# A change to a kernel

A Trainium2 kernel in Tile for eight cores. Each change is traced through the code before it is run; then its result is given, and at the end why.

## The inputs

From the reference program:

~~~python
D_MODEL = 1024
BATCH = 1
SEQ = 1024
DEPTH = 1
MIX_WIDTH = D_MODEL
HEAD_DIM = 64
NSA_HEADS = 8
NSA_KV_GROUPS = 2
HEADS_PER_GROUP = NSA_HEADS // NSA_KV_GROUPS
NSA_WIDTH = NSA_HEADS * HEAD_DIM
KV_WIDTH = NSA_KV_GROUPS * HEAD_DIM
CONV_WIDTH = MIX_WIDTH - NSA_WIDTH
CONV_GROUPS = CONV_WIDTH // HEAD_DIM
CONV_K = 3
CMP_STRIDE = 16
CMP_BLOCK = 2 * CMP_STRIDE
CMP_HIDDEN = 128
SLC_BLOCK = 64
SLC_TOPK = 8
WINDOW = 256
Q_BLOCK = 64
FORCE_BONUS = 1.0e4
N_BUCKETS = 32
MAX_DISTANCE = 128
MEM_HEADS = 4
MEM_HEAD_DIM = 64
MEM_WIDTH = MEM_HEADS * MEM_HEAD_DIM
MEM_LEN = 256
FFN_HIDDEN = -(-8 * D_MODEL // (3 * 256)) * 256
RMS_EPS = 1e-6
NEG_INF = -1e30
IN_SIZES = (NSA_WIDTH,) + (KV_WIDTH,) * 6 + (3 * NSA_HEADS,) + (CONV_WIDTH,) * 3
IN_WIDTH = sum(IN_SIZES)
IN_SPLITS = tuple(int(s) for s in np.cumsum(IN_SIZES)[:-1])
kernel_name = "hymba_nsa_shortconv_hybrid"
_drawn_inputs = setup_float32
def setup_float32(seed: int = 0) -> dict:
    key = jax.random.key(0)
    ks = jax.random.split(key, 24)
    f32 = jnp.float32
    nrm = lambda k, shape, fan_in: jax.random.normal(k, shape, f32) * fan_in ** -0.5
    gain = lambda k, shape: 1.0 + 0.05 * jax.random.normal(k, shape, f32)
    return {
        "x": jax.random.normal(ks[0], (BATCH, SEQ, D_MODEL), f32),
        "mem": jax.random.normal(ks[1], (BATCH, MEM_LEN, D_MODEL), f32),
        "rel_bias": 0.3 * jax.random.normal(ks[2], (NSA_HEADS, N_BUCKETS), f32),
        "norms": gain(ks[3], (DEPTH, 6, D_MODEL)),
        "mem_norm": gain(ks[4], (DEPTH, D_MODEL)),
        "gn_nsa": gain(ks[5], (DEPTH, NSA_WIDTH)),
        "gn_conv": gain(ks[6], (DEPTH, CONV_WIDTH)),
        "w_in": nrm(ks[7], (DEPTH, D_MODEL, IN_WIDTH), D_MODEL),
        "w_out": nrm(ks[8], (DEPTH, MIX_WIDTH, D_MODEL), MIX_WIDTH),
        "cmp_pe": 0.1 * jax.random.normal(ks[9], (DEPTH, CMP_BLOCK, HEAD_DIM), f32),
        "cmp_k_w1": nrm(ks[10], (DEPTH, CMP_BLOCK * HEAD_DIM, CMP_HIDDEN), CMP_BLOCK * HEAD_DIM),
        "cmp_k_w2": nrm(ks[11], (DEPTH, CMP_HIDDEN, HEAD_DIM), CMP_HIDDEN),
        "cmp_v_w1": nrm(ks[12], (DEPTH, CMP_BLOCK * HEAD_DIM, CMP_HIDDEN), CMP_BLOCK * HEAD_DIM),
        "cmp_v_w2": nrm(ks[13], (DEPTH, CMP_HIDDEN, HEAD_DIM), CMP_HIDDEN),
        "conv_w": nrm(ks[14], (DEPTH, CONV_K, CONV_WIDTH), CONV_K),
        "mem_wq": nrm(ks[15], (DEPTH, D_MODEL, MEM_WIDTH), D_MODEL),
        "mem_wkv": nrm(ks[16], (DEPTH, D_MODEL, 2 * MEM_WIDTH), D_MODEL),
        "mem_wo": nrm(ks[17], (DEPTH, MEM_WIDTH, D_MODEL), MEM_WIDTH),
        "ffn_wg": nrm(ks[18], (DEPTH, D_MODEL, FFN_HIDDEN), D_MODEL),
        "ffn_wu": nrm(ks[19], (DEPTH, D_MODEL, FFN_HIDDEN), D_MODEL),
        "ffn_wd": nrm(ks[20], (DEPTH, FFN_HIDDEN, D_MODEL), FFN_HIDDEN),
    }
def setup_float32(seed=0):
    import zlib
    import numpy as np
    out = dict(_drawn_inputs(seed))
    spreads = {}
    factors = {}
    for name, (base, spread) in spreads.items():
        noise = np.random.default_rng([zlib.crc32(name.encode()), seed]).standard_normal(out[name].shape)
        drawn = base * np.exp(spread * noise) if base else spread * noise
        out[name] = __import__('jax').numpy.asarray(drawn.astype(out[name].dtype))
    for name, factor in factors.items():
        out[name] = (out[name] * factor).astype(out[name].dtype)
    return out
def setup_inputs():
    return {k: jnp.asarray(v).astype(jnp.bfloat16) for k, v in setup_float32(0).items()}
~~~

## The kernel

This version passes the check below. Parts that the changes do not touch are left out, as marked.

~~~python
import math
import numpy as np
import ml_dtypes
import concourse.bass as bass
from concourse import mybir
from concourse.libnrt import PhysicalAddress, physical_to_logical_core_id
from concourse.replica_groups import get_dma_mask_from_physical
BF = mybir.dt.bfloat16
F32 = mybir.dt.float32
ACT = mybir.ActivationFunctionType
ALU = mybir.AluOpType
AX = mybir.AxisListType
NEG = -1e30
NB16 = ml_dtypes.bfloat16
BOFF = 1040
BLEN = 2048
def input_shard_spec():
    return {}
def _bucket(dist):
    n = np.maximum(dist, 0)
    nf = np.maximum(n, 1).astype(np.float32)
    large = 16 + (np.log(nf / np.float32(16)) / np.float32(math.log(128 / 16)) * np.float32(16)).astype(np.int32)
    large = np.minimum(large, 31)
    return np.where(n < 16, n, large)
def _tables():
    ident = np.eye(128, dtype=np.float32)
# ... lines 27 to 42 left out
    q = np.arange(128)
    for pid in range(8):
        for jr in range(16):
            j = jr + 2 * pid - 14
            cur = 14 + (q >= 64)
            valid = (j >= 0) & (jr <= cur)
            forced = (j == 0) | (jr == cur) | (jr == cur - 1)
            inv = np.where(valid, 0.0, NEG)
            tab[pid, :, jr] = np.where(valid, np.where(forced, 1e4, 0.0), NEG)
            tab[pid, :, 16 + jr] = inv
            if 0 <= j < 16:
                ovr[pid, 0:63, jr] = ov[:, j]
                ovr[pid, 64:127, jr] = ov[:, j]
        tab[pid, :, 32] = (128 * pid + q >= 31)
        tab[pid, :, 33] = NEG if pid < 1 else 0.0
        tab[pid, :, 34] = 1.0
        if pid == 0:
            tab[pid, 0:2, 34] = 0.0
        kk = q[:, None]
        qq = q[None, :]
        msk[pid] = np.where(kk <= qq, NEG, 0.0)
        if pid < 2:
            msk[pid] = NEG
    return ident, oh, ind, tab, msk, ovr
def kernel(tc, ins, outs):
    nc = tc.nc
    from contextlib import ExitStack
    es = ExitStack()
    E = mybir.EngineType
    with es:
        with tc.manual_schedule(engines={E.PE, E.Activation, E.DVE, E.SP, E.Pool}):
            x3, ev = _body(tc, nc, ins, outs, es)
        _tail(tc, nc, outs, x3, ev)
def _body(tc, nc, ins, outs, es):
# ... lines 77 to 85 left out
    d_ind = nc.inline_tensor(ind_np.astype(NB16), name="t_ind")
    pid = nc.partition_id()
    V, S, G, T, SY = nc.vector, nc.scalar, nc.gpsimd, nc.tensor, nc.sync
    cst = es.enter_context(tc.sbuf_pool(name="cst", bufs=1))
    wk = es.enter_context(tc.sbuf_pool(name="wk", bufs=2))
    wp = es.enter_context(tc.sbuf_pool(name="wp", bufs=12))
    ps_ctx = tc.psum_pool(name="ps", bufs=2)
    ps = ps_ctx.__enter__()
    dr = es.enter_context(tc.tile_pool(name="dr", bufs=1, space=bass.MemoryType.DRAM))
    def s1(name):
        return ps.tile([128, 512], F32, name=name, tag="s1")
    def s2(name):
        return ps.tile([128, 1024], F32, name=name, tag="s2")
    def so(name):
        return ps.tile([128, 512], F32, name=name, tag="o")
    def sT(name):
        return ps.tile([128, 1024], BF, name=name, tag="s1")
    SYNC = mybir.DependencyInfo(mybir.DependencyClass.Sync, mybir.DependencyReason.DATA)
    def after(a, b):
        tc.add_manual_dep(a.ins, b.ins.name, SYNC, reason="order")
    wq_list = []
    def wdma(out, in_, lag=3):
        d = SY.dma_start(out=out, in_=in_)
        if len(wq_list) >= lag:
            after(d, wq_list[-lag])
        wq_list.append(d)
        return d
    def ct(name, shape, dt=BF, tag=None):
        return cst.tile(shape, dt, name=name, tag=tag or name)
# ... lines 115 to 122 left out
    S.preload_act_table_set("natural_log_exp_and_others")
    SY.dma_start(out=xm[:], in_=x[bass.ds(pid * 128, 128), :])
    SY.dma_start(out=cpk[:], in_=d_pack[bass.ds(pid, 1), :, :].rearrange("a p c -> (a p) c"))
    oh = ct("oh", [33, BLEN], tag="biasP")
    SY.dma_start(out=oh[:], in_=d_oh[:, :])
    mine0 = ct("mine0", [128, 2, 2, 128], tag="mine0")
    for v, nm in enumerate(("cmp_k_w1", "cmp_v_w1")):
        SY.dma_start(out=mine0[:, v], in_=ins[nm][0, bass.ds(pid * 256, 256), :].rearrange("(c p) h -> p c h", p=128))
    xh = ct("xh", [18, 1024], tag="C")
    S.dma_start(out=xh[0:2, :], in_=x[bass.ds((pid * 128 + 1022) % 1024, 2), :])
    S.dma_start(out=xh[2:18, :], in_=x[bass.ds((pid * 128 + 128) % 1024, 16), :])
    colsA = ct("colsA", [48, 128])
    S.dma_start(out=colsA[:], in_=ins["norms"][0].rearrange("r (k p) -> (r k) p", p=128))
    rbT = ct("rbT", [33, 8])
    G.memset(rbT[32:33, :], 1.0)
    G.dma_start(out=rbT[0:32, :], in_=ins["rel_bias"].rearrange("h b -> b h"), allow_slow_non_contiguous=True)
    colsP = ct("colsP", [16, 128])
    G.dma_start(out=colsP[:], in_=ins["cmp_pe"][0].rearrange("(c r) d -> c (r d)", r=2))
    colsB = ct("colsB", [28, 128])
    w_in = ins["w_in"][0].rearrange("(k p) c -> p k c", p=128)
    def wt(shape, name):
        return wp.tile(shape, BF, name=name, tag="w")
    wkvA = wt([128, 8, 256], "wkvA")
    dA = SY.dma_start(out=wkvA[:], in_=w_in[:, :, 512:768])
    wkvh = []
    cw1 = wt([128, 8, 512], "cw1")
    every1 = ct("every1", [128, 15, 512], tag="ev")
    every2 = ct("every2", [64, 8, 32])
    every3 = ct("everym", [128, 8, 128])
    cc_ctx = tc.collective(replica_groups=[list(range(8))], shared_outs=[cw1[:], every1[:, 7:15, :], every2[:], every3[:]], sems=5)
    cc = cc_ctx.__enter__()
    cc.remote_dma_broadcast_einops(cw1[:], mine0.rearrange("p v c h -> p (v c h)"), remote_sem=cc.sems[3], repeat="R p f -> S p R f")
    G.dma_start(out=colsB[0:8, :], in_=ins["mem_norm"][0].rearrange("(k p) -> k p", p=128))
    G.dma_start(out=colsB[8:12, :], in_=ins["gn_nsa"][0].rearrange("(k p) -> k p", p=128))
    G.dma_start(out=colsB[12:16, :], in_=ins["gn_conv"][0].rearrange("(k p) -> k p", p=128))
    G.dma_start(out=colsB[16:28, :], in_=ins["conv_w"][0].rearrange("r (k p) -> (r k) p", p=128))
    cw2 = ct("cw2", [128, 2, 64])
    G.dma_start(out=cw2[:, 0, :], in_=ins["cmp_k_w2"][0])
    G.dma_start(out=cw2[:, 1, :], in_=ins["cmp_v_w2"][0])
    mrow = ct("mrow", [32, 1024], tag="vsel")
    G.dma_start(out=mrow[:], in_=ins["mem"][0, bass.ds(pid * 32, 32), :])
    kaug = ct("kaug", [80, 2, 8, 128])
    V.memset(every1[:, 0:7, :].bitcast(mybir.dt.uint32), 0)
    rhsC = ct("rhsC", [128, 2, 128])
    V.memset(rhsC[:], 0.0)
    wz = ct("wz", [128, 512])
    V.memset(wz[:], 0.0)
    def warm(ap, n):
        for _ in range(n):
            T.matmul(ap, lhsT=wz[:, 0:128], rhs=wz[:], start=True, stop=True, skip_group_check=True)
    eps = ct("eps", [128, 1], F32)
    V.memset(eps[:], 1e-6)
    ones = ct("ones", [128, 1])
    V.memset(ones[:], 1.0)
    pwz = so("pwz")
    warm(pwz[:], 5)
    kvP = ct("kvP", [128, 2, 3, 72])
    V.memset(kvP[:, :, 2, :], 0.0)
    junk = ct("junk", [128, 1024])
    mss = ct("mss", [128, 1], F32)
    junk2 = ct("junk2", [128, 512])
    def mean_sq(name, src, W, P=128):
        ss = ct(name, [128, 2], F32)
        H = src.shape[1] // 2
        S.activation(junk[0:P, 0:H], src[:, 0:H], ACT.Square, scale=1.0 / math.sqrt(W), accum_out=ss[0:P, 0:1])
        V.scalar_tensor_tensor(junk2[0:P, 0:H], src[:, H:2 * H], 1.0 / W, src[:, H:2 * H], ALU.mult, ALU.mult, accum_out=ss[0:P, 1:2])
        V.tensor_scalar(ss[0:P, 1:2], ss[0:P, 1:2], 1e-6, None, ALU.add)
        return ss
    def rs_of(name, ss, P=128, a=0):
        r = ct(name, [128, 1], F32)
        t = ct(name + "t", [128, 1], F32)
        S.activation(t[0:P], ss[0:P, a:a + 1], ACT.Ln, bias=ss[0:P, 1 - a:2 - a])
        S.activation(r[0:P], t[0:P], ACT.Exp, scale=-0.5)
        return r, t
    bsb = ct("bsb", [8, BLEN], tag="H")
    pb01 = s2("pb01")
    for i in range(2):
        T.matmul(pb01[0:8, i * 512:i * 512 + 512], lhsT=rbT[:], rhs=oh[:, i * 512:(i + 1) * 512], start=True, stop=True)
    pb2, pb3 = so("pb2"), so("pb3")
    for i, t in ((2, pb2), (3, pb3)):
        T.matmul(t[0:8, 0:512], lhsT=rbT[:], rhs=oh[:, i * 512:(i + 1) * 512], start=True, stop=True)
    rx, _ = rs_of("rx", mean_sq("ssx", xm, 1024))
    xn = ct("xn", [128, 1024], tag="A")
    V.tensor_scalar(xn[:], xm[:], rx[:], None, ALU.mult)
    ssh = mean_sq("ssh", xh[0:18, :], 1024, 18)
    S.copy(bsb[:, 0:1024], pb01[0:8, :])
    rh, _ = rs_of("rh", ssh, 18)
    colsT = ct("colsT", [128, 96], F32)
# ... lines 211 to 223 left out
    for k in range(5, 8):
        S.activation(xT[:, k, 2:130], pxb[:, (k - 5) * 128:(k - 4) * 128], ACT.Copy, scale=colsT[:, k:k + 1])
    S.copy(bsb[:, 1024:1536], pb2[0:8, :])
    S.copy(bsb[:, 1536:2048], pb3[0:8, :])
    pxh = sT("pxh")
    pxhv = pxh[:, 0:144].rearrange("p (k c) -> p k c", k=8)
# ... lines 230 to 237 left out
    pcs = [s2("pc0"), sT("pc1").bitcast(F32)]
    warm(pcs[0][:, 512:1024], 2)
    for v in range(2):
        pcv = pcs[v][:, 0:144].rearrange("p (g c) -> p g c", g=2)
        for k in range(8):
            for g in range(2):
                for par in range(2):
                    c = v * 128 + g * 64
                    T.matmul(pcv[par * 64:par * 64 + 64, g, :], lhsT=wkvA[:, k, c:c + 64],
                             rhs=xT[:, k, 2 + par:146:2], start=(k == 0 and g == 0), stop=(k == 7), skip_group_check=True)
        V.tensor_copy(kvP[:, v, 0:2, :], pcv)
    wq = wt([128, 8, 512], "wq")
    dbias = dr.tile([8, BLEN], BF, name="dbias")
# ... lines 251 to 255 left out
    def load_kv(hk):
        t = wt([128, 4, 536], "wkv%d" % hk)
        d = SY.dma_start(out=t[:], in_=w_in[:, hk * 4:hk * 4 + 4, 768:1304])
        wkvh.append(t)
        return d
    load_kv(0)
    for g in range(2):
        SY.dma_start(out=kaug[64:80, g, :, :], in_=d_ind[:, :].rearrange("j (p k) -> j p k", p=8))
    dfull = dbias[:, :]
    cmpb = ct("cmpb", [64, 8, 128])
    src = bass.AP(tensor=dfull.tensor, offset=dfull.offset + BOFF - 31 - 1008 + pid * 128, ap=[[16, 64], [BLEN, 8], [1, 128]])
    SY.dma_start(out=cmpb[:], in_=src)
    cc.wait_inc(cc.sems[3], 16, acquire=[cw1[:]])
    ph = so("ph")
    phv = ph[:, 0:48].rearrange("p (v g n) -> p v g n", v=2, g=3)
    for v in range(2):
        for c in range(16):
            T.matmul(phv[:, v], lhsT=cw1[:, c // 2, v * 256 + (c % 2) * 128:v * 256 + (c % 2) * 128 + 128], rhs=kvP[:, v, :, c:c + 57:8], start=(c == 0), stop=(c == 15))
    cvb = ct("cvb", [128, 2], F32)
    V.tensor_copy(cvb[:].unsqueeze(2), phv[:, :, 2, 0:1])
    hh = ct("hh", [128, 2, 16], F32)
    V.tensor_tensor(hh.rearrange("p v (g n) -> p v g n", g=2), phv[:, :, 0:2, :],
                    cvb[:].unsqueeze(2).unsqueeze(3).broadcast_to([128, 2, 2, 8]), ALU.add)
    h2 = ct("h2", [128, 2, 16], F32)
    CU = 2.0 * math.sqrt(2.0 / math.pi)
    V.scalar_tensor_tensor(h2[:], hh[:], -0.044715 * CU, hh[:], ALU.mult, ALU.mult)
    V.scalar_tensor_tensor(h2[:], h2[:], -CU, hh[:], ALU.add, ALU.mult)
    V.tensor_scalar(h2[:], h2[:], 80.0, None, ALU.min)
    he = ct("he", [128, 2, 16], F32)
    S.activation(he[:], h2[:], ACT.Exp)
    S.activation(junk[0:32, :], mrow[:], ACT.Square, scale=1.0 / 32, accum_out=mss[0:32])
    S.activation(mss[0:32], mss[0:32], ACT.Ln, bias=eps[0:32])
    S.activation(mss[0:32], mss[0:32], ACT.Exp, scale=-0.5)
    V.tensor_scalar(he[:], he[:], 1.0, None, ALU.add)
    V.reciprocal(he[:], he[:])
    gTc = ct("gTc", [128, 2, 16])
    V.tensor_tensor(gTc[:], hh[:], he[:], ALU.mult)
    pqs = [so("pqa"), sT("pqb").bitcast(F32)]
    def projq(ks):
        for k in ks:
            for m in range(4):
                T.matmul(pqs[m // 2][:, (m % 2) * 128:(m % 2) * 128 + 128], lhsT=wq[:, k, m * 128:(m + 1) * 128], rhs=xT[:, k, 2:130],
                         start=(k == 0 and m % 2 == 0), stop=(k == 7), skip_group_check=True)
    projq(range(4))
    for v in range(2):
        T.matmul(ph[0:64, 64 + 16 * v:80 + 16 * v], lhsT=cw2[:, v, :], rhs=gTc[:, v, :], start=True, stop=True)
    mine2 = ct("mine2", [64, 32])
    m2 = V.tensor_copy(mine2[:], ph[0:64, 64:96])
    cc.remote_dma_broadcast_einops(every2[:], mine2[:], remote_sem=cc.sems[1], repeat="R p f -> S p R f")
    mn = ct("mn", [32, 1024], tag="acc")
    G.tensor_scalar(mn[:], mrow[:], mss[0:32], None, ALU.mult)
    projq(range(4, 8))
    qaug = ct("qaug", [80, 8, 128], tag="qaug")
    pqv = [t[:, 0:256].rearrange("p (m q) -> p m q", m=2) for t in pqs]
    V.tensor_scalar(qaug[0:64, 0:4:2, :], pqv[0][0:64], 0.125, None, ALU.mult)
    S.mul(qaug[0:64, 5:8:2, :], pqv[1][64:128], 0.125)
    V.tensor_scalar(qaug[0:64, 4:8:2, :], pqv[1][0:64], 0.125, None, ALU.mult)
    S.mul(qaug[0:64, 1:4:2, :], pqv[0][64:128], 0.125)
    d = load_kv(1)
    after(d, m2)
    wq_list.append(d)
    biasP = ct("biasP", [128, 8, 256], tag="biasP")
    src = bass.AP(tensor=dfull.tensor, offset=dfull.offset + BOFF - 127, ap=[[1, 128], [BLEN, 8], [1, 256]])
    d = SY.dma_start(out=biasP[:], in_=src)
    wq_list.append(d)
    wcv = w_in[:, :, 1304:2840].rearrange("p k (j c) -> p k j c", j=3)
    wconv = [wt([128, 8, 512], "wc%d" % i) for i in range(3)]
    def load_conv(mh, i):
        return wdma(wconv[i][:, :, mh * 256:mh * 256 + 256], wcv[:, :, i, mh * 256:mh * 256 + 256])
    load_conv(0, 0)
    kwin = ct("kwin", [64, 2, 3, 128])
    vwin = ct("vwin", [128, 3, 128])
    pcm = so("pcm")
    pcmv = pcm.rearrange("p (h n) -> p h n", h=8)
    for h in range(8):
        T.matmul(pcmv[:, h, :], lhsT=cmpb[:, h, :], rhs=jflip[0:64, 64:128], start=(h == 0), stop=False, skip_group_check=True)
    cc.wait_inc(cc.sems[1], 16, acquire=[every2[:]])
    kvc = ct("kvc", [64, 2, 2, 64])
    V.tensor_copy(kvc.rearrange("p v g (r n) -> p (v g) r n", r=8),
                  every2[:].rearrange("p r (c n) -> p c r n", n=8))
    for h in (0, 2, 5, 7, 4, 6, 1, 3):
        T.matmul(pcmv[:, h, :], lhsT=qaug[0:64, h, :], rhs=kvc[:, 0, h // 4, :], start=False, stop=True, skip_group_check=True)
    mc = ct("mc", [128, 8], F32)
    ec = ct("ec", [128, 8, 64], F32)
    G4 = [slice(0, 4), slice(4, 8)]
    V.tensor_reduce(mc[:], pcmv, axis=AX.X, op=ALU.max)
    for hs in G4:
        V.tensor_tensor(ec[:, hs], pcmv[:, hs], mc[:, hs].unsqueeze(2).broadcast_to([128, 4, 64]), ALU.subtract)
        S.activation(ec[:, hs], ec[:, hs], ACT.Exp)
    pk = s2("pk")
    def proj(ks):
        for k in ks:
            for i, (c, o) in enumerate(((0, 0), (256, 128), (128, 512), (384, 640))):
                wv = wkvh[k // 4][:, k % 4, c:c + 128]
                xv = xT[:, k, 2:130]
                T.matmul(pk[:, o:o + 128], lhsT=wv if i < 2 else xv, rhs=xv if i < 2 else wv,
                         start=(k == 0 and i % 2 == 0), stop=(k == 7), skip_group_check=True)
    mine1 = ct("mine1", [128, 512])
    proj(range(8))
    for i in range(2):
        m1b = S.copy(mine1[:, i * 256:i * 256 + 256], pk[:, i * 512:i * 512 + 256])
        cc.remote_dma_broadcast_einops(every1[:, 7:15, i * 256:i * 256 + 256], mine1[:, i * 256:i * 256 + 256], remote_sem=cc.sems[(0, 4)[i]], repeat="R p f -> S p R f")
    after(load_conv(0, 1), m1b)
    load_conv(0, 2)
    for i in range(3):
        load_conv(1, i)
    wmkv = wt([128, 8, 512], "wmkv")
    for i in range(2):
        wdma(wmkv[:, 4 * i:4 * i + 4], ins["mem_wkv"][0].rearrange("(k p) c -> p k c", p=128)[:, 4 * i:4 * i + 4, :])
    w_out = ins["w_out"][0].rearrange("(k p) c -> p k c", p=128)
    wo2 = []
    for i in (1, 0):
        t = wt([128, 4, 1024], "wout%d" % i)
        for j in range(2):
            wdma(t[:, 2 * j:2 * j + 2], w_out[:, 4 * i + 2 * j:4 * i + 2 * j + 2, :])
        wo2.insert(0, t)
    wmqo = wt([128, 4096], "wmqo")
    wmq = wmqo[:, 0:2048].rearrange("p (k c) -> p k c", k=8)
    wmo = wmqo[:, 2048:4096].rearrange("p (k c) -> p k c", k=2)
    wdma(wmq, ins["mem_wq"][0].rearrange("(k p) c -> p k c", p=128))
    wdma(wmo, ins["mem_wo"][0].rearrange("(k p) c -> p k c", p=128))
    gb = []
    for i, r in enumerate((1, 3, 5)):
        gb.append(ct("gb%d" % i, [128, 1024]))
        wdma(gb[i][:], ins["norms"][0, r:r + 1, :].broadcast_to([128, 1024]))
    wgd = ins["ffn_wg"][0].rearrange("(k p) c -> p k c", p=128)
    wud = ins["ffn_wu"][0].rearrange("(k p) c -> p k c", p=128)
    wdd = ins["ffn_wd"][0].rearrange("(k p) c -> p k c", p=128)
    NBt = 6
    gts, uts, dts = [], [], []
    def load_gu(b):
        n = 512 if b < 5 else 256
        tg = wt([128, 8, n], "wg%d" % b)
        for j in range(2):
            wdma(tg[:, 4 * j:4 * j + 4], wgd[:, 4 * j:4 * j + 4, b * 512:b * 512 + n])
        tu = wt([128, 8, n], "wu%d" % b)
        for j in range(2):
            wdma(tu[:, 4 * j:4 * j + 4], wud[:, 4 * j:4 * j + 4, b * 512:b * 512 + n])
        gts.append(tg)
        uts.append(tu)
    def load_d(b):
        nt = 4 if b < 5 else 2
        td = wt([128, nt, 1024], "wd%d" % b)
        for j in range(nt // 2):
            wdma(td[:, 2 * j:2 * j + 2], wdd[:, b * 4 + 2 * j:b * 4 + 2 * j + 2, :])
        dts.append(td)
    G.tensor_scalar(biasP[:, :, 128:256], biasP[:, :, 128:256], tab[:, 33:34], None, ALU.add)
    pg = sT("pg").bitcast(F32)
    for k in range(8):
        T.matmul(pg[:, 0:24], lhsT=xT[:, k, 2:130], rhs=wkvh[k // 4][:, k % 4, 512:536], start=(k == 0), stop=(k == 7))
    gate = ct("gate", [128, 8, 3], F32)
    gatef = gate.rearrange("p h b -> p (h b)")
    S.mul(gatef, pg[:, 0:24], -1.0)
    pcolb = sT("pcolb")
    T.transpose(pcolb[:, 0:28], colsB[:], ident[0:28, 0:28])
    S.copy(colsT[:, 48:76], pcolb[:, 0:28])
    sc = ct("sc", [128, 8], F32)
    pcb = ct("pcb", [128, 8, 64])
    for hs in G4:
        V.tensor_reduce(sc[:, hs], ec[:, hs], axis=AX.X, op=ALU.add)
    V.tensor_scalar(sc[:], sc[:], 1e-30, None, ALU.max)
    V.reciprocal(sc[:], sc[:])
    for hs in G4:
        V.scalar_tensor_tensor(pcb[:, hs], ec[:, hs], tab[:, 32:33], sc[:, hs].unsqueeze(2).broadcast_to([128, 4, 64]), ALU.mult, ALU.mult)
    pcbv = pcb.rearrange("p (m a) n -> p m (a n)", m=4)
    pT = ct("pT", [128, 4, 128])
    pim = so("pim")
    for g in range(2):
        pct = sT("pct%d" % g)
        for i in range(2):
            T.transpose(pct[:, i * 128:(i + 1) * 128], pcbv[:, 2 * g + i, :], ident[:])
        V.tensor_copy(pT[:, 2 * g:2 * g + 2, :], pct[:, 0:256].rearrange("p (m q) -> p m q", m=2))
    for m in range(4):
        T.matmul(pim[:, (m // 2) * 16:(m // 2) * 16 + 16], lhsT=pT[:, m, :], rhs=ovr[:], start=(m == 0), stop=(m % 2 == 1), skip_group_check=True)
    score = ct("score", [128, 2, 16], F32)
    V.tensor_tensor(score[:], pim[:, 0:32].rearrange("p (g j) -> p g j", g=2), tab[:, 0:16].unsqueeze(1).broadcast_to([128, 2, 16]), ALU.add)
    m8 = ct("m8", [128, 2, 8], F32)
    rep = ct("rep", [128, 2, 16], F32)
    mkb = ct("mkb", [128, 2, 16])
    for g in range(2):
        V.max(m8[:, g], score[:, g])
    for g in range(2):
        V.match_replace(rep[:, g], m8[:, g], score[:, g], 3e30)
    V.tensor_scalar(rep[:], rep[:], 1e30, NEG, ALU.is_lt, ALU.mult)
    V.tensor_tensor(mkb[:], rep[:], tab[:, 16:32].unsqueeze(1).broadcast_to([128, 2, 16]), ALU.add)
    for g in range(2):
        pmk = so("pmk%d" % g) if g == 0 else sT("pmk1").bitcast(F32)
        T.matmul(pmk[64:80, 0:128], lhsT=mkb[:, g], rhs=ident[:], start=True, stop=True)
        (V.tensor_copy if g == 0 else S.copy)(qaug[64:80, 4 * g:4 * g + 4, :], pmk[64:80, 0:128].unsqueeze(1).broadcast_to([16, 4, 128]))
    cc.wait_inc(cc.sems[0], 16, acquire=[every1[:, 7:15, 0:256]])
    V.tensor_copy(kwin[:, 0], every1[0:64, bass.ds(pid + 5, 3), 128:256])
    S.copy(kwin[:, 1], every1[64:128, bass.ds(pid + 5, 3), 128:256])
    cc.wait_inc(cc.sems[4], 16, acquire=[every1[:, 7:15, 256:512]])
    vsel = ct("vsel", [128, 8, 128], tag="vsel")
    G.tensor_copy(vwin[:], every1[:, bass.ds(pid + 5, 3), 384:512])
    G.tensor_copy(vsel[:], every1[:, bass.ds(pid, 8), 256:384])
    wrm = so("wrm")
    def mem_rows():
        pmT = sT("pmT")
        pmTv = pmT[:, 0:256].rearrange("p (k c) -> p k c", k=8)
        for k in range(8):
            T.transpose(pmTv[:, k, :], mn[:, k * 128:(k + 1) * 128], ident[0:32, 0:32])
        memT = ct("memT", [128, 8, 32])
        V.tensor_tensor(memT[:], pmTv, colsT[:, 48:56].unsqueeze(2).broadcast_to([128, 8, 32]), ALU.mult)
        return memT
    def gates():
        V.tensor_scalar(gatef, gatef, 80.0, None, ALU.min)
        S.activation(gatef, gatef, ACT.Exp)
        V.tensor_scalar(gatef, gatef, 1.0, None, ALU.add)
        V.reciprocal(gatef, gatef)
    negw = ct("negw", [128, 8], F32)
    sw = ct("sw", [128, 8], F32)
    pws, pew, ptw = {}, {}, {}
    po_w = None
    def winA(hp):
        pw = s2("pw%d" % hp)
        pws[hp] = pw.rearrange("p (a k) -> p a k", a=2)
        for a in range(2):
            h = hp * 2 + a
            T.matmul(pws[hp][:, a, 0:384], lhsT=qaug[0:64, h, :], rhs=kwin[:, h // 4].rearrange("p a k -> p (a k)"), start=True, stop=False, skip_group_check=True)
            T.matmul(pws[hp][:, a, 0:128], lhsT=wmask[:], rhs=ident[:], start=False, stop=False, skip_group_check=True)
            T.matmul(pws[hp][:, a, 128:256], lhsT=biasP[:, h, 128:256], rhs=jflip[:], start=False, stop=False, skip_group_check=True)
            T.matmul(pws[hp][:, a, 256:384], lhsT=biasP[:, h, 0:128], rhs=jflip[:], start=False, stop=True, skip_group_check=True)
    def winM(hp):
        winR(hp)
        winE(hp)
    def winR(hp):
        V.tensor_reduce(negw[:, 2 * hp:2 * hp + 2], pws[hp][:, :, 0:384], axis=AX.X, op=ALU.max, negate=True)
    def winE(hp):
        pe = wk.tile([128, 8, 128], BF, name="pexp", bufs=2)
        pew[hp] = pe
        for a in range(2):
            h = hp * 2 + a
            S.activation(pe[:, 3 * a:3 * a + 3, :], pws[hp][:, a, 0:384].rearrange("p (t k) -> p t k", t=3), ACT.Exp, bias=negw[:, h:h + 1], accum_out=sw[:, h:h + 1])
    def winT(hp, eng):
        pt = sT("ptp%d" % hp)
        for i in range(6):
            T.transpose(pt[:, i * 128:(i + 1) * 128], pew[hp][:, i, :], ident[:])
        st = wk.tile([128, 8, 128], BF, name="pts", bufs=3)
        ptw[hp] = st
        v = pt[:, 0:768].rearrange("p (t q) -> p t q", t=6)
        if eng == "v":
            V.tensor_copy(st[:, 0:6, :], v)
        else:
            S.copy(st[:, 0:6, :], v)
    def winV(hp):
        for a in range(2):
            h = hp * 2 + a
            g = h // 4
            for p in range(3):
                T.matmul(po_w[:, h * 64:(h + 1) * 64], lhsT=ptw[hp][:, 3 * a + p, :], rhs=vwin[:, p, g * 64:(g + 1) * 64],
                         start=(h == 0 and p == 0), stop=(p == 2), skip_group_check=True)
    negs = ct("negs", [128, 8], F32)
    ssl = ct("ssl", [128, 8], F32)
    pss_, pes, pts = {}, {}, {}
    def selA(h):
        g = h // 4
        pS = s2("pS%d" % h)
        pss_[h] = pS
        for c in range(2):
            T.matmul(pS[:, c * 512:(c + 1) * 512], lhsT=qaug[:, h, :], rhs=kaug[:, g, c * 4:c * 4 + 4, :].rearrange("p a k -> p (a k)"),
                     start=True, stop=(c == 0), skip_group_check=True)
        T.matmul(pS[:, 768:896], lhsT=biasP[:, h, 128:256], rhs=jflip[:], start=False, stop=False, skip_group_check=True)
        T.matmul(pS[:, 896:1024], lhsT=biasP[:, h, 0:128], rhs=jflip[:], start=False, stop=True, skip_group_check=True)
    def selR(h):
        V.tensor_reduce(negs[:, h:h + 1], pss_[h][:], axis=AX.X, op=ALU.max, negate=True)
    def selE(h):
        pe = wk.tile([128, 8, 128], BF, name="pexp", bufs=2)
        pes[h] = pe
        S.activation(pe[:], pss_[h].rearrange("p (t k) -> p t k", t=8), ACT.Exp, bias=negs[:, h:h + 1], accum_out=ssl[:, h:h + 1])
    def selT(h):
        pt = sT("pts%d" % h)
        for i in range(8):
            T.transpose(pt[:, i * 128:(i + 1) * 128], pes[h][:, i, :], ident[:])
        st = wk.tile([128, 8, 128], BF, name="pts", bufs=3)
        pts[h] = st
        v = pt.rearrange("p (t q) -> p t q", t=8)
        if h in (2, 5):
            S.copy(st[:], v)
        else:
            V.tensor_copy(st[:], v)
    def selV(h, po, first):
        g = h // 4
        for p in range(8):
            T.matmul(po[:, h * 64:(h + 1) * 64], lhsT=pts[h][:, p, :], rhs=vsel[:, p, g * 64:(g + 1) * 64],
                     start=(first and p == 0), stop=(p == 7), skip_group_check=True)
    ogT = ct("ogT", [128, 4, 128])
    sqc = ct("sqc", [128, 4, 128], tag="mine0")
    pvs, ys = {}, {}
    def convc(m, j):
        if j == 0:
            pvs[m] = so("pv%d" % m)
        pv = pvs[m]
        for k in range(8):
            T.matmul(pv[:, j * 130:(j + 1) * 130], lhsT=wconv[j][:, k, m * 128:(m + 1) * 128], rhs=xT[:, k, 0:130], start=(k == 0), stop=(k == 7))
        if j < 2:
            return
        cv = wk.tile([128, 3, 130], F32, name="cv")
        S.copy(cv[:], pv[:, 0:390].rearrange("p (j c) -> p j c", j=3))
        u = wk.tile([128, 130], F32, name="u")
        G.tensor_tensor(u[:], cv[:, 1], cv[:, 2], ALU.mult)
        y = wk.tile([128, 128], F32, name="y", bufs=4)
        y2 = wk.tile([128, 128], F32, name="y2")
        G.tensor_scalar(y[:], u[:, 2:130], colsT[:, 64 + m:65 + m], None, ALU.mult)
        G.tensor_scalar(y2[:], u[:, 1:129], colsT[:, 68 + m:69 + m], None, ALU.mult)
        G.tensor_tensor(y[:], y[:], y2[:], ALU.add)
        G.tensor_scalar(y2[:], u[:, 0:128], colsT[:, 72 + m:73 + m], None, ALU.mult)
        G.tensor_tensor(y[:], y[:], y2[:], ALU.add)
        G.tensor_tensor(y[:], y[:], cv[:, 0, 2:130], ALU.mult)
        ys[m] = y
    def conv_end(m):
        S.activation(sqc[:, m, :], ys[m][:], ACT.Square)
        S.activation(ogT[:, m, :], ys[m][:], ACT.Copy, scale=colsT[:, 60 + m:61 + m])
    accb = ct("accb", [128, 8, 64])
    acc = ct("acc", [128, 8, 64], F32)
    tc_ = ct("tcmp", [128, 8, 64], F32)
    def rsum(name, s, hs, br):
        r = ct(name, [128, 8], F32)
        V.tensor_scalar(r[:, hs], s[:, hs], 1e-30, None, ALU.max)
        V.reciprocal(r[:, hs], r[:, hs])
        V.tensor_tensor(r[:, hs], r[:, hs], gate[:, hs, br], ALU.mult)
        return r[:, hs].unsqueeze(2)
    A8 = slice(0, 8)
    vdup = ct("vdup", [64, 2, 2, 64])
# ... lines 580 to 583 left out
    def f_win():
        rw = rsum("rw", sw, A8, 2)
        V.tensor_tensor(acc[:], po_w.rearrange("p (h d) -> p h d", h=8), rw.broadcast_to([128, 8, 64]), ALU.mult)
    def f_poc1():
        pvt = sT("pvt")
        for g in range(2):
            T.transpose(pvt[:, g * 64:(g + 1) * 64], vdup[:, g].rearrange("p a n -> p (a n)"), ident[0:64, 0:64])
        pvt2 = pvt[:, 0:128].rearrange("p (g d) -> p g d", g=2)
        V.tensor_copy(rhsC[0:64, :, 0:64], pvt2[0:64])
        V.tensor_copy(rhsC[64:128, :, 64:128], pvt2[64:128])
    def f_poc2():
        poc = so("poc")
        for m in range(4):
            T.matmul(poc[:, m * 128:(m + 1) * 128], lhsT=pT[:, m, :], rhs=rhsC[:, m // 2, :], start=True, stop=True)
        V.tensor_tensor(tc_[:], poc.rearrange("p (h d) -> p h d", h=8), gate[:, :, 0:1].broadcast_to([128, 8, 64]), ALU.mult)
        G.tensor_tensor(acc[:], acc[:], tc_[:], ALU.add)
    def f_mem():
        pkm = so("pkm")
        for m in range(4):
            for k in range(8):
                T.matmul(pkm[:, m * 32:(m + 1) * 32], lhsT=wmkv[:, k, m * 128:(m + 1) * 128], rhs=memT[:, k, :], start=(k == 0), stop=(k == 7))
        V.tensor_copy(mine3[:], pkm[:, 0:128])
        cc.remote_dma_broadcast_einops(every3[:], mine3[:], remote_sem=cc.sems[2], repeat="R p f -> S p R f")
    def fold_sel(g):
        hs = G4[g]
        rs_ = rsum("rs%d" % g, ssl, hs, 1)
        V.tensor_tensor(ft[:, hs], pos[g].rearrange("p (h d) -> p h d", h=8)[:, hs], rs_.broadcast_to([128, 4, 64]), ALU.mult)
    items = [("w", i) for i in range(4)] + [("s", i) for i in range(8)]
    def doA(it):
        if it[0] == "w":
            winA(it[1])
        else:
            selA(it[1])
    def doR(it):
        (winR if it[0] == "w" else selR)(it[1])
    def doE(it):
        (winE if it[0] == "w" else selE)(it[1])
    def doT(it):
        if it[0] == "w":
            winT(it[1], "v")
        else:
            selT(it[1])
    def doV(it):
        if it[0] == "w":
            winV(it[1])
        else:
            g = it[1] // 4
            if g not in pos:
                pos[g] = so("po_s%d" % g)
            selV(it[1], pos[g], it[1] % 4 == 0)
    def fill(i):
        if 1 <= i < 9:
            m = (i - 1) // 2
            if i % 2 == 1:
                convc(m, 0)
                convc(m, 1)
            else:
                convc(m, 2)
        if i == 3:
            gates()
        if i == 4:
            f_win()
        if i == 6:
            f_poc1()
        if i == 8:
            f_poc2()
        if i == 9:
            f_mem()
    warm(wrm[:], 2)
    for i in range(2):
        doA(items[i])
        if i == 1:
            memT = mem_rows()
            warm(wrm[:], 4)
        doR(items[i])
        doE(items[i])
    for g in range(2):
        V.tensor_copy(kaug[0:64, g], every1[g * 64:g * 64 + 64, bass.ds(pid, 8), 0:128])
    for i in range(12):
        if i == 1:
            po_w = so("po_w")
        doT(items[i])
        if i + 2 < 12:
            doA(items[i + 2])
            doR(items[i + 2])
        if i >= 1:
            doV(items[i - 1])
        fill(i)
        if i + 2 < 12:
            doE(items[i + 2])
        if i in (5, 7, 9, 11):
            conv_end((i - 5) // 2)
        if i == 8:
            fold_sel(0)
        if i == 11:
            V.tensor_tensor(accb[:, G4[0]], acc[:, G4[0]], ft[:, G4[0]], ALU.add)
    G.tensor_tensor(wmq, wmq, colsT[:, 16:24].unsqueeze(2).broadcast_to([128, 8, 256]), ALU.mult)
    pss = so("pss")
    for m in range(4):
        T.matmul(pss[:, 0:1], lhsT=sqc[:, m, :], rhs=ones[:], start=(m == 0), stop=(m == 3))
    rcv = ct("rcv", [128, 1], F32)
    S.activation(rcv[:], pss[:, 0:1], ACT.Ln, bias=eps[:], scale=1.0 / 512)
    S.activation(rcv[:], rcv[:], ACT.Exp, scale=-0.5)
    hconv = ct("hconv", [128, 1024])
    phc = s2("phc")
    for c in range(2):
        for m in range(4):
            T.matmul(phc[:, c * 512:(c + 1) * 512], lhsT=ogT[:, m, :], rhs=wo2[1][:, m, c * 512:(c + 1) * 512], start=(m == 0), stop=(m == 3))
        S.activation(hconv[:, c * 512:(c + 1) * 512], phc[:, c * 512:(c + 1) * 512], ACT.Copy, scale=rcv[:])
        if c == 0:
            doV(items[11])
            fold_sel(1)
            V.tensor_tensor(accb[:, G4[1]], acc[:, G4[1]], ft[:, G4[1]], ALU.add)
    pot = sT("pot")
    potv = pot[:, 0:512].rearrange("p (m q) -> p m q", m=4)
    oT = ct("oT", [128, 4, 128])
    accf = accb.rearrange("p h d -> p (h d)")
    ssn = ct("ssn", [128, 1], F32)
# ... lines 702 to 717 left out
    wzp = pz.tile([128, 512], F32, name="wzp")
    def bk(name, dt=F32):
        return pb8.tile([128, 512 if dt == F32 else 1024], dt, name=name, tag="b")
    ph1 = [bk("ph1a"), bk("ph1b")]
    for c in range(2):
        cs = slice(c * 512, (c + 1) * 512)
        for m in range(4):
            T.matmul(ph1[c][:], lhsT=oT[:, m, :], rhs=wo2[0][:, m, cs], start=(m == 0), stop=False)
        T.matmul(ph1[c][:], lhsT=ident[:], rhs=hc2[:, cs], start=False, stop=True)
    def resid(name, pp, gbt, eps_ap, xi, xo):
        ss = ct(name + "ss", [128, 2], F32)
# ... lines 729 to 740 left out
        V.tensor_tensor(xo[:, H1], xi[:, H1], tt[:, H1], ALU.add)
        return tt
    x1 = ct("x1", [128, 1024])
    tt1 = resid("r1", ph1, gb[0], epsn[:], xm, x1)
    px1 = [bk("px1a"), bk("px1b")]
    for k in range(8):
        T.matmul(px1[k // 4][:, (k % 4) * 128:(k % 4) * 128 + 128], lhsT=xm[:, k * 128:(k + 1) * 128], rhs=ident[:], start=(k % 4 == 0), stop=False, skip_group_check=True)
    cc.wait_inc(cc.sems[2], 16, acquire=[every3[:]])
    cc_ctx.__exit__(None, None, None)
# ... lines 750 to 758 left out
    G.tensor_copy(kmT.rearrange("p o (r c) -> p o r c", r=8), every3[:, :, 0:64].rearrange("p r (o c) -> p o r c", o=2))
    warm(wzp[:], 5)
    for k in range(8):
        T.matmul(px1[k // 4][:, (k % 4) * 128:(k % 4) * 128 + 128], lhsT=tt1[:, k * 128:(k + 1) * 128], rhs=ident[:], start=False, stop=True, skip_group_check=True)
    x1T = ct("x1T", [128, 8, 128], tag="A")
    S.copy(x1T[:, 0:4], px1[0].rearrange("p (k q) -> p k q", k=4))
    V.tensor_copy(x1T[:, 4:8], px1[1].rearrange("p (k q) -> p k q", k=4))
    warm(wzp[:], 2)
    pqm = bk("pqm")
    for k in range(8):
        for m in range(2):
            T.matmul(pqm[:, m * 128:(m + 1) * 128], lhsT=wmq[:, k, m * 128:(m + 1) * 128], rhs=x1T[:, k, :],
                     start=(k == 0 and m == 0), stop=(k == 7), skip_group_check=True)
    ssx1 = ct("ssx1", [128, 2], F32)
    S.activation(junk[:, H0], x1[:, H0], ACT.Square, scale=1.0 / 32, accum_out=ssx1[:, 0:1])
# ... lines 774 to 779 left out
    V.tensor_scalar(r2s[:], r2[:], 0.125, None, ALU.mult)
    S.copy(vm[:], pvmv)
    pSm = [bk("pSm0"), bk("pSm1")]
    for b in range(2):
        for o in range(2):
            T.matmul(pSm[b][:, o * 256:o * 256 + 256], lhsT=qmT[b * 64:b * 64 + 64, o, :], rhs=kmT[b * 64:b * 64 + 64, o, :], start=True, stop=True)
    warm(wzp[:], 5)
    pm_ = ct("pm_", [128, 4, 256], tag="qaug")
    smm = ct("smm", [128, 4], F32)
    ptm = ct("ptm", [128, 8, 128], tag="vsel")
# ... lines 790 to 796 left out
    for b in range(2):
# ... lines 798 to 803 left out
        if b == 0:
            warm(wzp[:], 2)
    V.reciprocal(smm[:], smm[:])
    pom = bk("pom")
    for a in range(4):
        b, o = a // 2, a % 2
        h = 2 * o + b
        for i in range(2):
            T.matmul(pom[:, h * 64:(h + 1) * 64], lhsT=ptm[:, a * 2 + i, :], rhs=vm[:, i, o, b * 64:(b + 1) * 64], start=(a == 0 and i == 0), stop=(i == 1), skip_group_check=True)
    warm(wzp[:], 2)
    om = ct("om", [128, 2, 2, 64])
    V.tensor_tensor(om[:], pom[:, 0:256].rearrange("p (o b d) -> p o b d", o=2, b=2),
# ... lines 816 to 821 left out
    V.tensor_copy(omT[:], pmt[:, 0:256].rearrange("p (m q) -> p m q", m=2))
    warm(wzp[:], 1)
    ph2 = [bk("ph2a"), bk("ph2b")]
    for c in range(2):
        cs = slice(c * 512, (c + 1) * 512)
        for m in range(2):
            T.matmul(ph2[c][:], lhsT=omT[:, m, :], rhs=wmo[:, m, cs], start=(m == 0), stop=(m == 1))
    warm(wzp[:], 12)
    x2 = ct("x2", [128, 1024], tag="C")
    resid("r2", ph2, gb[1], 1e-6, x1, x2)
# ... lines 832 to 845 left out
    for k in range(5, 8):
        S.activation(x2T[:, k, :], px2[1][:, (k - 5) * 128:(k - 4) * 128], ACT.Copy, scale=colsT[:, 32 + k:33 + k])
    warm(wzp[:], 2)
    S.preload_act_table_set("silu_and_others")
    for b in range(NBt):
        load_gu(b)
    hT = ct("hT", [128, 22, 128], tag="H")
    for b in range(NBt):
# ... lines 854 to 860 left out
        sg = wk.tile([128, 512], BF, name="sg")
# ... lines 862 to 877 left out
    ev = ct("every3", [128, 8, 1024], tag="ev")
    G.memset(ev[:].bitcast(mybir.dt.uint32), 0)
    return x3, ev
def _tail(tc, nc, outs, x3, ev):
    H = [slice(0, 512), slice(512, 1024)]
    own = outs[0][0, 0:128, :]
    ov = outs[0][0].rearrange("(r p) c -> p r c", p=128)
    with tc.collective(replica_groups=[list(range(8))], shared_outs=[ev[:]], sems=2) as c2:
        for arm in tc.SwitchCoreId([mybir.EngineType.Pool]):
            rank = arm.logical % 8
            base = arm.pa.phys - arm.pa.pnc
# ... lines 889 to 895 left out
            else:
                for h in range(2):
                    c2.remote_dma(ev[:, rank, H[h]], x3[:, H[h]], remote_sem=c2.sems[h], pid=to.pnc, routing_id=to.rid,
                                  dma_engine_mask=mask[rank])
    nc.scalar.dma_start(out=own, in_=x3[:])
# ... lines 901 to 904 left out
~~~

## The check

Each version is built for the chip and then run in the instruction-level simulator with its race detector on. The run must end, and the outputs must be finite and agree with the reference within bounds. A version can fail by a data race, a semaphore race, a deadlock, NaN or inf, wrong values, a read of memory that it has not written, or a refusal by the build. The simulator fills memory that was never written with NaN and refuses most reads of bytes that still belong to an earlier tile. Tile gives a tile its slot at its first write; tiles of one tag take their slots in the order in which the code first writes them, while other ready work may be reordered; a deadlock over slots is found when the kernel is built.

## Change 1, to the kernel above

~~~diff
--- before.py
+++ after.py
@@ -161,8 +161,13 @@
     G.dma_start(out=cw2[:, 1, :], in_=ins["cmp_v_w2"][0])
     mrow = ct("mrow", [32, 1024], tag="vsel")
     G.dma_start(out=mrow[:], in_=ins["mem"][0, bass.ds(pid * 32, 32), :])
-    kaug = ct("kaug", [80, 2, 8, 128])
-    V.memset(every1[:, 0:7, :].bitcast(mybir.dt.uint32), 0)
+    kaug = ct("kaug", [128, 2, 8, 128])
+    kwin = ct("kwin", [128, 2, 3, 128])
+    qaug = ct("qaug", [128, 8, 128], tag="qaug")
+    V.memset(kaug[64:128].bitcast(mybir.dt.uint32), 0)
+    V.memset(kwin[64:128].bitcast(mybir.dt.uint32), 0)
+    V.memset(qaug[64:128].bitcast(mybir.dt.uint32), 0)
+    G.memset(every1[:, 0:7, :].bitcast(mybir.dt.uint32), 0)
     rhsC = ct("rhsC", [128, 2, 128])
     V.memset(rhsC[:], 0.0)
     wz = ct("wz", [128, 512])
@@ -305,7 +310,6 @@
     mn = ct("mn", [32, 1024], tag="acc")
     G.tensor_scalar(mn[:], mrow[:], mss[0:32], None, ALU.mult)
     projq(range(4, 8))
-    qaug = ct("qaug", [80, 8, 128], tag="qaug")
     pqv = [t[:, 0:256].rearrange("p (m q) -> p m q", m=2) for t in pqs]
     V.tensor_scalar(qaug[0:64, 0:4:2, :], pqv[0][0:64], 0.125, None, ALU.mult)
     S.mul(qaug[0:64, 5:8:2, :], pqv[1][64:128], 0.125)
@@ -323,7 +327,6 @@
     def load_conv(mh, i):
         return wdma(wconv[i][:, :, mh * 256:mh * 256 + 256], wcv[:, :, i, mh * 256:mh * 256 + 256])
     load_conv(0, 0)
-    kwin = ct("kwin", [64, 2, 3, 128])
     vwin = ct("vwin", [128, 3, 128])
     pcm = so("pcm")
     pcmv = pcm.rearrange("p (h n) -> p h n", h=8)
@@ -351,7 +354,10 @@
                 T.matmul(pk[:, o:o + 128], lhsT=wv if i < 2 else xv, rhs=xv if i < 2 else wv,
                          start=(k == 0 and i % 2 == 0), stop=(k == 7), skip_group_check=True)
     mine1 = ct("mine1", [128, 512])
-    proj(range(8))
+    wr0 = so("wr0")
+    proj(range(4))
+    warm(wr0[:], 2)
+    proj(range(4, 8))
     for i in range(2):
         m1b = S.copy(mine1[:, i * 256:i * 256 + 256], pk[:, i * 512:i * 512 + 256])
         cc.remote_dma_broadcast_einops(every1[:, 7:15, i * 256:i * 256 + 256], mine1[:, i * 256:i * 256 + 256], remote_sem=cc.sems[(0, 4)[i]], repeat="R p f -> S p R f")
@@ -409,6 +415,7 @@
     pcolb = sT("pcolb")
     T.transpose(pcolb[:, 0:28], colsB[:], ident[0:28, 0:28])
     S.copy(colsT[:, 48:76], pcolb[:, 0:28])
+    warm(wr0[:], 2)
     sc = ct("sc", [128, 8], F32)
     pcb = ct("pcb", [128, 8, 64])
     for hs in G4:
@@ -427,6 +434,7 @@
         V.tensor_copy(pT[:, 2 * g:2 * g + 2, :], pct[:, 0:256].rearrange("p (m q) -> p m q", m=2))
     for m in range(4):
         T.matmul(pim[:, (m // 2) * 16:(m // 2) * 16 + 16], lhsT=pT[:, m, :], rhs=ovr[:], start=(m == 0), stop=(m % 2 == 1), skip_group_check=True)
+    warm(wr0[:], 3)
     score = ct("score", [128, 2, 16], F32)
     V.tensor_tensor(score[:], pim[:, 0:32].rearrange("p (g j) -> p g j", g=2), tab[:, 0:16].unsqueeze(1).broadcast_to([128, 2, 16]), ALU.add)
     m8 = ct("m8", [128, 2, 8], F32)
@@ -443,21 +451,20 @@
         T.matmul(pmk[64:80, 0:128], lhsT=mkb[:, g], rhs=ident[:], start=True, stop=True)
         (V.tensor_copy if g == 0 else S.copy)(qaug[64:80, 4 * g:4 * g + 4, :], pmk[64:80, 0:128].unsqueeze(1).broadcast_to([16, 4, 128]))
     cc.wait_inc(cc.sems[0], 16, acquire=[every1[:, 7:15, 0:256]])
-    V.tensor_copy(kwin[:, 0], every1[0:64, bass.ds(pid + 5, 3), 128:256])
-    S.copy(kwin[:, 1], every1[64:128, bass.ds(pid + 5, 3), 128:256])
+    V.tensor_copy(kwin[0:64, 0], every1[0:64, bass.ds(pid + 5, 3), 128:256])
+    S.copy(kwin[0:64, 1], every1[64:128, bass.ds(pid + 5, 3), 128:256])
     cc.wait_inc(cc.sems[4], 16, acquire=[every1[:, 7:15, 256:512]])
     vsel = ct("vsel", [128, 8, 128], tag="vsel")
     G.tensor_copy(vwin[:], every1[:, bass.ds(pid + 5, 3), 384:512])
     G.tensor_copy(vsel[:], every1[:, bass.ds(pid, 8), 256:384])
     wrm = so("wrm")
+    memT = ct("memT", [128, 8, 32])
     def mem_rows():
         pmT = sT("pmT")
         pmTv = pmT[:, 0:256].rearrange("p (k c) -> p k c", k=8)
         for k in range(8):
             T.transpose(pmTv[:, k, :], mn[:, k * 128:(k + 1) * 128], ident[0:32, 0:32])
-        memT = ct("memT", [128, 8, 32])
         V.tensor_tensor(memT[:], pmTv, colsT[:, 48:56].unsqueeze(2).broadcast_to([128, 8, 32]), ALU.mult)
-        return memT
     def gates():
         V.tensor_scalar(gatef, gatef, 80.0, None, ALU.min)
         S.activation(gatef, gatef, ACT.Exp)
@@ -472,7 +479,7 @@
         pws[hp] = pw.rearrange("p (a k) -> p a k", a=2)
         for a in range(2):
             h = hp * 2 + a
-            T.matmul(pws[hp][:, a, 0:384], lhsT=qaug[0:64, h, :], rhs=kwin[:, h // 4].rearrange("p a k -> p (a k)"), start=True, stop=False, skip_group_check=True)
+            T.matmul(pws[hp][:, a, 0:384], lhsT=qaug[:, h, :], rhs=kwin[:, h // 4].rearrange("p a k -> p (a k)"), start=True, stop=False, skip_group_check=True)
             T.matmul(pws[hp][:, a, 0:128], lhsT=wmask[:], rhs=ident[:], start=False, stop=False, skip_group_check=True)
             T.matmul(pws[hp][:, a, 128:256], lhsT=biasP[:, h, 128:256], rhs=jflip[:], start=False, stop=False, skip_group_check=True)
             T.matmul(pws[hp][:, a, 256:384], lhsT=biasP[:, h, 0:128], rhs=jflip[:], start=False, stop=True, skip_group_check=True)
@@ -641,6 +648,9 @@
                 convc(m, 2)
         if i == 3:
             gates()
+            keys(1)
+        if i == 2:
+            mem_rows()
         if i == 4:
             f_win()
         if i == 6:
@@ -653,12 +663,12 @@
     for i in range(2):
         doA(items[i])
         if i == 1:
-            memT = mem_rows()
             warm(wrm[:], 4)
         doR(items[i])
         doE(items[i])
-    for g in range(2):
+    def keys(g):
         V.tensor_copy(kaug[0:64, g], every1[g * 64:g * 64 + 64, bass.ds(pid, 8), 0:128])
+    keys(0)
     for i in range(12):
         if i == 1:
             po_w = so("po_w")
~~~

### Trace

**Step 1. The hunks.**
- H1: `kaug`, `kwin` and `qaug` become 128 partitions and are created early. Three V memsets zero rows 64:128, and the `every1[:, 0:7]` memset moves from V to G.
- H2, H3: the old `qaug` and `kwin` creations go.
- H4: `wr0 = so("wr0")`, PSUM tag "o" with two slots. `proj` is split at k=4 around `warm(wr0[:], 2)`.
- H5, H6: `warm(wr0[:], 2)` after `pcolb`, and `warm(wr0[:], 3)` after the `pim` matmuls.
- H7: `kwin` writes are limited to rows 0:64, and `memT` is created outside `mem_rows`.
- H8: `winA` contracts over all 128 rows.
- H9, H10: `mem_rows()` moves to `fill(2)`. The `kaug` copies become `keys(0)` before the loop and `keys(1)` in `fill(3)`.

**Step 2. Space and shape.** Per partition, `kaug` is 2·8·128·2 = 4096 bytes, `kwin` 1536 and `qaug` 2048, the same before and after, since only the partition count grew. Tag "qaug" is later taken by `pm_`, 4·256·2 = 2048 bytes. No space sum moves. The memsets start at partition 64, span 64 partitions and reinterpret rows of an even number of bf16 elements as uint32. `kwin[64:128]` has inner runs of 128 elements, which become 64 words. All of these are legal on V.

**Step 3. Are all rows read by `selA` written?** The operand `lhsT=qaug[:, h, :]` now takes rows 0:128. Rows 0:64 come from the four `qaug[0:64, ...]` writes. With strides 0:4:2, 5:8:2, 4:8:2 and 1:4:2, these cover heads 0,2 / 5,7 / 4,6 / 1,3, so all eight. Rows 64:80 come from the `pmk` copies for both g, and rows 80:128 from the memset. For `kaug`, rows 0:64 come from `keys(g)`, 64:80 from `d_ind` for both g, and 80:128 from the memset. The padding product is 0·0. The DMA into `kaug[64:80]` and the copies into `qaug[64:80]` overwrite memset bytes. Both pairs are accesses of one tile in program order, so Tile places a wait between them. Values and coverage hold.

**Step 4. Does the mask leak into the window scores?** `winA` now multiplies `qaug` rows 64:80 by `kwin` rows 64:80. Those `kwin` rows hold zero from `V.memset(kwin[64:128]...)`, and nothing else writes them: H7 narrows both copies to `kwin[0:64, ...]`. The `qaug` side holds `mkb`. It is `rep` in {0, -1e30} plus 0 or -1e30, so at worst -2e30, which is finite in bf16. Zero times a finite value is zero, with no NaN. Every one of the 128 `kwin` rows is written for both groups before item ("w", 0). The contribution is exactly zero.

**Step 5. The memset of `every1` on Pool.** It writes slots 0:7 and the broadcasts fill 7:15, so the bytes are disjoint. Its readers are the `kwin`, `vwin`, `vsel` and `keys` copies with `bass.ds(pid, 8)` or `bass.ds(pid + 5, 3)`. For pid=0 the first covers slots 0..7, seven of them zeroed; for pid=7 it covers 7..14. V and S readers get a cross-engine wait on the Pool memset. For the Pool readers `vwin` and `vsel`, the Trainium skill (GPSIMD Engine Reference) warns that consecutive Pool instructions do not order different Q7 cores. Here writer and reader use the same partitions, hence the same core, and Tile tracks the pair besides. Pool memsets touch SBUF only, so the operand is legal. The memset waits for nothing that comes later on Pool.

**Step 6. Slots of tag "o" with `wr0`.** First writes in code order run `ph`, `pqa`, `pcm`, `wr0`, `pim`, `pmk0`, `wrm`, `po_w`, `pv0`.
- `pcm` takes the slot of `ph`, whose last reader is `m2`.
- `wr0` takes the slot of `pqa`, whose readers are the V and S writes of `qaug[0:64, 0:4:2]` and `qaug[0:64, 1:4:2]`. Both are queued before the `proj` hunk and need only `projq`.
- `pim` needs a slot while `wr0` lives on. It must get that of `pcm`, whose last readers are the `ec` subtractions on V. V issues those before the work that makes `pT`, which the `pim` matmuls need anyway.
- `pmk0` comes with `pim` perhaps still live. `wr0` ended with `warm(wr0[:], 3)`, ahead of `pmk0` on the PE queue.
- `wrm` follows `pim`, last read by `score`, which `mkb` already needs.

Does one extra tile upset the later alternation? Both slots are alike and the order of later tiles is unchanged, so the pairs only swap places. No PE wait here depends on a later PE instruction.

**Step 7. `wr0` and open groups.** `pk` holds a group open from k=3 to k=4 while `warm` runs with `start=True`. The Trainium skill (PSUM) says a `first_mm` clears only the bank it writes. `wr0` has its own bank and `pk` its own two, so the partial sums survive. `proj(range(4))` and `proj(range(4, 8))` keep `start` at k=0 and `stop` at k=7. Nothing reads `wr0`, so no value depends on it. The warm after `pcolb` and the one after `pim` likewise write only the `wr0` bank, with `wz` set long before.

**Step 8. `mem_rows` at i=2.** `mn` has tag "acc" with one slot, and `acc` uses that tag too, so does the move put a read after the taking of the slot? The first printed write of `acc` is in `f_win`, at i=4, while the transposes of `mn` are issued in `fill(2)`. V at i=4 waits for earlier PE work, so the order holds with two iterations to spare. `memT` is bound in `_body` and its only printed reader is `f_mem` at i=9. In tag "s1", at i=2, `ptp2` is written, then `pmT`, then `ptp3` at i=3. `pmT` needs `ptp1` released by the V copy of `doT(items[1])`, and `ptp3` needs `ptp2` released by its V copy at i=2. Both copies stand ahead on V. `colsT[:, 48:56]` was written by S earlier. No cycle arises.

**Step 9. `keys(1)` at i=3.** `selA(4)` is item 8, issued by `doA(items[i + 2])` at i=6. `selA(0)` is item 4, at i=2, after `keys(0)`, and it reads only `kaug[:, 0]`. Items 4 to 7 all have g=0. At i=3 `doA` issues `selA(1)` before `fill(3)`; even if tracking were by whole tile, V would only wait for a PE instruction already issued. `every1` is read again well before `cc_ctx.__exit__`, and after both acquires. The nested name `keys` is bound before the main loop first calls `fill`. The copy has one SBUF input, so it is not the two-input case in which V can hang.

**Step 10. Left-out lines.** Lines 580 to 583, `_tail`, part of `_tables` and part of `resid` are unseen; the change does not alter them and nothing is assumed of them.

**Step 11. Weighing.** No fault was found. The riskiest new access is the move of the `mn` transposes past the place where `acc` might take its slot; it is closed by `if i == 4: f_win()` following `if i == 2: mem_rows()`. Next comes the 128-row contraction in `winA`, closed by the `kwin[64:128]` memset. The forecast is a pass, with the remaining doubt on slot handling of "o".

Verdict before the run: it passes the check (chance of passing: 88 in 100).

### Result

The version passed the check.

## Why change 1 passed

A near version deadlocked:

~~~text
concourse.bass_interp.DeadlockException: Deadlock detected!
Tile pv2_871 (needed by I-872, InstMatmult from kernel.py::557) is waiting for a slot of tag 'o' of pool 'ps' (bufs=2); all of that tag's slots are held by po_s0_862, po_w_661.
Tile acc_600 (needed by I-842, InstTensorTensor from kernel.py::593) is waiting for a slot of tag 'acc' (without tag= or offset=, a tile's tag is its name) of pool 'cst' (bufs=1); all of that tag's slots are held by mn_403.
[cut]
~~~

From that version to this one:

~~~diff
--- before.py
+++ after.py
@@ -650,5 +650,5 @@
             gates()
             keys(1)
-        if i == 5:
+        if i == 2:
             mem_rows()
         if i == 4:
~~~

The placement of `mem_rows()` in `fill` could most easily have broken. `mn` carries `tag="acc"`, and the tile `acc` uses its own name as tag, so both share one slot (bufs=1). `acc` is first written in `f_win` at i=4, and that write waits until every reader of `mn` is done. Those readers are the PE transposes in `mem_rows`.

With `if i == 2:` they precede `f_win` in code order, on a PE queue that needs nothing from `acc`. `f_win` then runs and frees `po_w`.

The near version had `if i == 5:`. At i=5 `doV` had given `po_s0` one "o" slot, and `po_w` held the other until `f_win` read it. `convc(2, 0)` runs before `mem_rows` in `fill(5)`, so the PE waits for a slot for `pv2`. `f_win` waits for `mn`, whose transposes are queued behind that matmul. This is the message: `pv2_871` blocked by `po_s0_862, po_w_661`, and `acc_600` blocked by `mn_403`.

The deciding slot rule, one slot per buf of a tag, released after its tile's last access (here a read), comes from the code's tags, the stated slot rules and the message. That PE keeps the code's order is read from `tc.manual_schedule(engines={E.PE, E.Activation, E.DVE, E.SP, E.Pool})`, and the message fits it. Before the change, `memT = mem_rows()` ran ahead of the loop `for i in range(12)`.

The trace in hindsight. The forecast was right. Step 8 decided it: it found that `mn` and `acc` share the one slot of tag "acc" and placed the transposes at i=2 ahead of `f_win` at i=4. It did not follow how a later place would close a cycle through `po_w` and `pv2`. Step 10 is false in a detail: most of `_tail` is printed, and its list leaves out other gaps, such as lines 211 to 223 and 702 to 717. The byte counts 4096, 1536 and 2048, the "o" order in step 6 and the item numbers in step 9 recount correctly. The pass settles the doubt over "o" slots with `wr0`, though step 6's list starts at `ph`. No step settles anything about the chip beyond the build and simulator.

To carry over. When moving the last reader of a tile whose tag another tile shares with bufs=1, check that it stays ahead, on its engine's queue, of any instruction that needs a slot freed only by the new tile's first writer.
